# A change to a kernel

A Trainium2 kernel in Tile. Each change is traced through the code before it is run; then its result is given, and at the end why.

## The inputs

From the reference program:

~~~python
D_MODEL = 1024
BATCH = 1
SEQ = 1024
DEPTH = 2
HEAD_DIM = 64
N_HEADS = D_MODEL // HEAD_DIM
HEADS_A = 3 * N_HEADS // 8
HEADS_B = N_HEADS // 4
KV_HEADS_B = HEADS_B // 2
HEADS_C = N_HEADS - HEADS_A - HEADS_B
DILATED_PAIRS = ((128, 1), (512, 4), (2048, 16))
WINDOW_B = 128
MLSTM_CHUNK = 64
CONV_WIDTH = 5
FORGET_BIAS_LO = 3.0
FORGET_BIAS_HI = 6.0
N_BUCKETS = 32
REL_MAX_DIST = 1024
D_FF = -(-8 * D_MODEL // (3 * 256)) * 256
PLE_DIM = 256
EPS = 1e-6
NEG = -1e30
COL_SIZES = (HEADS_A * HEAD_DIM,) * 3 + (HEADS_B * HEAD_DIM, KV_HEADS_B * HEAD_DIM, KV_HEADS_B * HEAD_DIM) + (HEADS_C * HEAD_DIM,) * 4 + (4 * HEADS_C,)
D_IN = sum(COL_SIZES)
kernel_name = "hybrid_dilated_swa_mlstm_encoder"
_drawn_inputs = setup_inputs
def setup_inputs(seed: int = 0) -> dict:
    key = jax.random.key(seed)
    ks = jax.random.split(key, 16)
    f32 = jnp.float32
    def nrm(k, shape, s):
        return jax.random.normal(k, shape, f32) * s
    fb = jnp.linspace(FORGET_BIAS_LO, FORGET_BIAS_HI, HEADS_C, dtype=f32)
    zb = jnp.zeros((HEADS_C,), f32)
    return {
        'x': nrm(ks[0], (BATCH, SEQ, D_MODEL), 1.0),
        'p': nrm(ks[1], (DEPTH, BATCH, SEQ, PLE_DIM), 1.0),
        'rel_bias': nrm(ks[2], (N_BUCKETS, HEADS_A + HEADS_B), 0.2),
        'attn_norm': 1.0 + nrm(ks[3], (DEPTH, D_MODEL), 0.05),
        'w_in': nrm(ks[4], (DEPTH, D_MODEL, D_IN), D_MODEL ** -0.5),
        'qk_conv': nrm(ks[5], (DEPTH, CONV_WIDTH, 2 * HEADS_C * HEAD_DIM), CONV_WIDTH ** -0.5),
        'gate_bias': jnp.concatenate([zb, fb, zb, fb])[None] + nrm(ks[6], (DEPTH, 4 * HEADS_C), 0.1),
        'sink_logits': nrm(ks[7], (DEPTH, HEADS_B), 0.5),
        'mlstm_norm': 1.0 + nrm(ks[8], (DEPTH, HEADS_C * HEAD_DIM), 0.05),
        'w_out': nrm(ks[9], (DEPTH, D_MODEL, D_MODEL), D_MODEL ** -0.5),
        'ffn_norm': 1.0 + nrm(ks[10], (DEPTH, D_MODEL), 0.05),
        'w_up': nrm(ks[11], (DEPTH, D_MODEL, 2 * D_FF), D_MODEL ** -0.5),
        'w_down': nrm(ks[12], (DEPTH, D_FF, D_MODEL), D_FF ** -0.5),
        'ple_proj': nrm(ks[13], (DEPTH, PLE_DIM, D_MODEL), PLE_DIM ** -0.5),
        'ple_gate': nrm(ks[14], (DEPTH, D_MODEL, D_MODEL), D_MODEL ** -0.5),
        'final_norm': 1.0 + nrm(ks[15], (D_MODEL,), 0.05),
    }
def setup_inputs(seed=0):
    import zlib
    import numpy as np
    out = dict(_drawn_inputs(seed))
    spreads = {}
    factors = {'sink_logits': 64.0, 'rel_bias': 2.682}
    for name, (base, spread) in spreads.items():
        noise = np.random.default_rng([zlib.crc32(name.encode()), seed]).standard_normal(out[name].shape)
        drawn = base * np.exp(spread * noise) if base else spread * noise
        out[name] = __import__('jax').numpy.asarray(drawn.astype(out[name].dtype))
    for name, factor in factors.items():
        out[name] = (out[name] * factor).astype(out[name].dtype)
    return out
~~~

## The kernel

This version passes the check below. Parts that the changes do not touch are left out, as marked.

~~~python
import math
from contextlib import ExitStack
import numpy as np
import concourse.bass as bass
import concourse.tile as tile
from concourse import bacc as _bacc
from concourse import mybir
from concourse._compat import with_exitstack
from concourse.bass_utils import run_bass_kernel_spmd
from concourse.masks import make_identity
F32 = mybir.dt.float32
F32R = mybir.dt.float32r
AF = mybir.ActivationFunctionType
OP = mybir.AluOpType
AX = mybir.AxisListType
PSUM = bass.MemoryType.PSUM
DRAM = bass.MemoryType.DRAM
P = 128
S = 1024
D = 1024
DEPTH = 2
HD = 64
HA, HB, HC = 6, 4, 6
DFF = 2816
NFF = DFF // P
PLE = 256
NB = 32
EPS = 1e-6
NEG = -1e30
KT = D // P
NCH = S // P
GROUPS = ((64, 1, 1), (64, 4, 1), (128, 8, 2), (128, 1, 1))
FFN_CHUNKS = (8, 6, 6, 2)
NHEAD = 2
NLATE = 2
NIN = 26
def ap_of(base, dims, offset):
    return bass.AP(base.tensor, base.offset + offset, dims)
def mix(*streams):
    live = [[0.0, i, g, rate] for i, (g, rate) in enumerate(streams)]
# ... lines 41 to 55 left out
def drain(g):
    for _ in g:
        pass
class Trunk:
    def __init__(self, ctx, tc, t):
        self.tc, self.nc, self.t = tc, tc.nc, t
        ent = ctx.enter_context
        self.const = ent(tc.tile_pool(name="const", bufs=1))
        self.big = ent(tc.tile_pool(name="big", bufs=16))
        self.rhs = ent(tc.tile_pool(name="rhs", bufs=32))
        self.sm = ent(tc.tile_pool(name="sm", bufs=2))
        self.ps = ent(tc.tile_pool(name="ps", bufs=1, space=PSUM))
        self.dram = ent(tc.tile_pool(name="dram", bufs=1, space=DRAM))
# ... lines 69 to 77 left out
        self.hl = {}
    def nm(self, s):
        self.n += 1
        return f"{s}{self.n}"
    def slot(self, s, dt=F32):
        return self.big.tile([P, S], dt, tag="s4", name=self.nm(s))
    def aslot(self, s, dt=F32):
        return self.att.tile([P, S], dt, tag="a4", name=self.nm(s), bufs=7)
    def half(self, s, dt=F32):
        return self.sm.tile([P, 512], dt, tag="s2", name=self.nm(s), bufs=10)
    def bank(self, s, tag="a"):
        return self.ps.tile([P, 512], F32, tag=tag, name=self.nm(s), bufs=6 if tag == "a" else 2)
    def pairs(self, n, s, pool=None):
        pool = pool or self.rhs
        return [[tuple(pool.tile([P, 512], F32R, tag="hl", name=self.nm(s)) for _ in range(2)) for _ in range(2)]
                for _ in range(n)]
    def split(self, pair, src, cs=slice(0, 512)):
        nc = self.nc
        hi, lo = pair
        nc.scalar.copy(hi[:, cs], src)
        nc.vector.tensor_tensor(lo[:, cs], src, hi.bitcast(F32)[:, cs], OP.subtract)
    def plan(self, shape, *srcs):
        self.jobs.append((shape, srcs))
    def load(self, j):
        nc = self.nc
        while self.idma < len(self.jobs):
            shape, srcs = self.jobs[self.idma]
            if self.idma > j + (self.ahead if len(srcs) == 1 else 1):
                break
            n = math.prod(shape)
            ws = []
            for src in srcs:
                w = self.slot("wr")
                dst = w[:, :n]
                if len(shape) == 2:
                    dst = dst.rearrange("p (f c) -> p f c", f=shape[0])
                nc.sync.dma_start(dst, src)
                ws.append(w)
            self.raw[self.idma] = ws, n
            self.idma += 1
    def fetch(self, j, further=1):
        self.load(j)
        while self.isplit < len(self.jobs) and self.isplit <= j + further:
            if len(self.jobs[self.isplit][1]) > 1:
                break
            (w,), n = self.raw.pop(self.isplit)
            hl = self.wslot("wh", F32R), self.wslot("wl", F32R)
            self.split(hl, w[:, :n], slice(0, n))
            self.hl[self.isplit] = hl
            self.isplit += 1
    def factors(self, j, skip=0):
        nc = self.nc
        self.load(j)
        (a, b), _ = self.raw.pop(j)
        self.isplit = j + 1
        ops = self.hl[j] = []
        lo, hi = slice(0, 512), slice(512, 1024)
        def put(src):
            w = self.slot("wf", F32R)
            ops.append((w[:, lo], w[:, hi]))
            self.split(ops[-1], src)
        for cs in (lo, hi)[skip:]:
            put(a[:, cs])
            yield
        s1, s2 = (self.fs.tile([P, 512], F32, tag="s", name=self.nm("s")) for _ in range(2))
        nc.gpsimd.tensor_tensor(s1, b[:, lo], b[:, hi], OP.add)
        nc.gpsimd.tensor_tensor(s2, s1, a[:, lo], OP.subtract)
        put(s2)
        yield
        put(s1)
        yield
        nc.gpsimd.tensor_tensor(s2, a[:, hi], s2, OP.subtract)
        put(s2)
        yield
        nc.gpsimd.tensor_tensor(s1, a[:, lo], b[:, lo], OP.subtract)
        put(s1)
        yield
        put(b[:, hi])
    def take(self, further=1):
        j = self.njob
        self.njob += 1
        self.fetch(j, further)
        return self.hl.pop(j)
    def product(self, hl, rhs, hf, ps, c0=0):
        nc = self.nc
        hi, lo = hl
        n = len(rhs)
        for k, r in enumerate(rhs):
            rh, rl = r[hf]
            ks = slice(c0 + k * P, c0 + k * P + P)
            nc.tensor.matmul(ps, hi[:, ks], rh, start=k == 0, stop=False)
            nc.tensor.matmul(ps, hi[:, ks], rl, start=False, stop=False)
            nc.tensor.matmul(ps, lo[:, ks], rh, start=False, stop=k == n - 1)
            if k < n - 1:
                yield 650.0
    def dense(self, rhs, halves, *evacs, after=None, tag="d"):
        hls = [self.take(int(e is evacs[-1] and len(evacs) == 1)) for e in evacs]
        for hf in halves:
            for i, evac in enumerate(evacs):
                ps = self.bank("pd", tag)
                yield from self.product(hls[i], rhs, hf, ps)
                if after is not None:
                    after()
                    after = None
                evac(hf, slice(hf * 512, hf * 512 + 512), ps)
                yield 650.0
    def setup(self):
        nc, t, c = self.nc, self.t, self.const
        self.ident = c.tile([P, P], F32, name="ident")
        make_identity(nc, self.ident)
        one = self.half("one")[:, 0:P]
        nc.vector.memset(one, 1.0)
        self.ones = c.tile([P, P], F32R, name="ones")
        nc.vector.tensor_copy(self.ones, one)
        self.eps = c.tile([P, 1], F32, name="eps")
        nc.vector.memset(self.eps, EPS)
        self.g = c.tile([P, 5, KT], F32, name="gains")
        nc.sync.dma_start(self.g, t["norms"])
        self.convw = c.tile([P, DEPTH, 6, 5], F32, name="convw")
        nc.sync.dma_start(self.convw, t["convw"])
        self.mnorm = c.tile([P, DEPTH, 3], F32, name="mnorm")
        nc.sync.dma_start(self.mnorm, t["mnorm"])
        nc.vector.tensor_scalar(self.mnorm, self.mnorm, 0.5, None, OP.mult)
        self.gbias = c.tile([64, DEPTH, 2], F32, name="gbias")
        nc.sync.dma_start(self.gbias, t["gbias"])
        self.sink = c.tile([P, DEPTH * HB], F32, name="sink")
        nc.sync.dma_start(self.sink, ap_of(t["sink"], [[0, P], [1, DEPTH * HB]], 0))
        self.nsink = c.tile([P, DEPTH * HB], F32, name="nsink")
        nc.vector.tensor_scalar(self.nsink, self.sink, -1.0, None, OP.mult)
    def tables(self):
        nc, t = self.nc, self.t
        n = 4 * (HA + HB)
        self.vecd = self.dram.tile([4, HA + HB, 512], F32, name="vecd")
        self.vrep = self.dram.tile([4, HA + HB, P, 512], F32, name="vrep")
        rb, oh, mk, rbr, ohr = (self.rhs.tile([P, 512], dt, tag="hl", name=self.nm("tb")) for dt in (F32, F32, F32, F32R, F32R))
        nc.sync.dma_start(oh, t["onehot"])
        nc.gpsimd.memset(rb[:, :n], 0.0)
        for g in range(4):
            nc.sync.dma_start(rb[g * NB : g * NB + NB, g * (HA + HB) : (g + 1) * (HA + HB)], t["rel_bias"])
        nc.sync.dma_start(mk[:n], t["bandmask"])
        nc.gpsimd.tensor_copy(ohr, oh)
        nc.vector.tensor_copy(rbr[:, :n], rb[:, :n])
        nc.vector.tensor_tensor(rbr[:, n : 2 * n], rb[:, :n], rbr[:, :n].bitcast(F32), OP.subtract)
        ps = self.bank("pv")
        for i in range(2):
            nc.tensor.matmul(ps[:n], rbr[:, i * n : i * n + n], ohr, start=i == 0, stop=i == 1)
        nc.vector.tensor_tensor(mk[:n], ps[:n], mk[:n], OP.add)
        nc.sync.dma_start(self.vecd.rearrange("g h c -> (g h) c"), mk[:n])
    def copies(self):
        nc = self.nc
        for g in range(4):
            h0, nh = (HA, HB) if g == 3 else (0, HA)
            nc.sync.dma_start(self.vrep[g, h0 : h0 + nh], ap_of(self.vecd, [[512, nh], [0, P], [1, 512]], (g * (HA + HB) + h0) * 512))
    def scratch(self):
        self.xd = self.dram.tile([KT, P, S], F32, name="xd")
        self.ud = self.dram.tile([3, S, HA * 66], F32, name="ud")
        self.yd = self.dram.tile([S, (HA + HC) * HD], F32, name="yd")
        self.sgd = self.dram.tile([3, P, S], F32, name="sgd")
        self.gd = self.dram.tile([NFF, P, S], F32, name="gd")
        self.md = self.dram.tile([64, S], F32, name="md")
        self.ad = self.dram.tile([64, NCH], F32, name="ad")
    def toeplitz(self, dst, g, h0, nh, width, shift, rows):
        src = ap_of(self.vrep, [[511, rows], [P * 512, nh], [1, width]], (g * (HA + HB) + h0) * P * 512 + shift)
        self.nc.sync.dma_start(dst, src)
    def squares(self, acc, xs, k):
        nc = self.nc
        a = acc[k % 2]
        if k < 2:
            nc.scalar.activation(a, xs, AF.Square)
        else:
            sq = self.half("sq")
            nc.scalar.activation(sq, xs, AF.Square)
            (nc.gpsimd if k in (2, 4) else nc.vector).tensor_tensor(a, a, sq, OP.add)
    def rsqrt(self, r, v, t, scale):
        nc = self.nc
        nc.scalar.activation(r, v, AF.Ln, scale=scale, bias=self.eps)
        nc.vector.tensor_scalar(t, v, -0.5 * scale, -0.5 * EPS, OP.mult, OP.add)
        nc.scalar.activation(r, r, AF.Exp, scale=-0.5)
        nc.vector.tensor_tensor(t, t, r, OP.mult)
        nc.vector.tensor_tensor(t, t, r, OP.mult)
        nc.vector.scalar_tensor_tensor(r, t, 1.5, r, OP.add, OP.mult)
    def logs(self):
        self.tc.keep_in_program_order(self.nc.scalar.preload_act_table_set("natural_log_exp_and_others"))
    def rstd(self, acc):
        nc = self.nc
        ps = self.bank("pn")
        for i, a in enumerate(acc):
            hl = self.half("ah", F32R), self.half("al", F32R)
            self.split(hl, a)
            nc.tensor.matmul(ps, self.ones, hl[0], start=i == 0, stop=False)
            nc.tensor.matmul(ps, self.ones, hl[1], start=False, stop=i == 1)
        r, t = self.half("rs"), self.half("rt")
        self.rsqrt(r, ps, t, 1.0 / D)
        return r
    def normalise(self, x, gi, acc, h, hf):
        return lambda: self.normed(x, gi, self.rstd(acc), h, hf)
    def normed(self, x, gi, r, h, hf):
        nc = self.nc
        cs = slice(hf * 512, hf * 512 + 512)
        for k in range(KT):
            y = self.half("ny")
            h[k][hf] = tuple(self.rhs.tile([P, 512], F32R, tag="hl", name=self.nm("h")) for _ in range(2))
            hi, lo = h[k][hf]
            nc.vector.scalar_tensor_tensor(y, x[k][:, cs], self.g[:, gi, k : k + 1], r, OP.mult, OP.mult)
            nc.scalar.copy(hi, y)
            if k % 2:
                nc.gpsimd.tensor_tensor(lo, y, hi.bitcast(F32), OP.subtract)
            else:
                nc.vector.tensor_tensor(lo, y, hi.bitcast(F32), OP.subtract)
    def ev_copy(self, dst, scale=None):
        nc = self.nc
        def f(hf, cs, ps):
            if scale is None:
                nc.scalar.copy(dst[:, cs], ps)
            else:
                nc.scalar.activation(dst[:, cs], ps, AF.Copy, scale=scale)
        return f
    def tokens(self, tl, g, T):
        if g == 0:
            return tl[:, T * P : T * P + P]
        if g == 1:
            return tl.rearrange("p (n r) -> p r n", r=4)[:, T // 2, (T % 2) * P : (T % 2) * P + P]
        return tl.rearrange("p (n r) -> p r n", r=8)[:, T, :]
    def values(self, vt, g, dst):
        nc = self.nc
        for i in range(2):
            ps = self.bank("pvt")
            for j in range(4):
                nc.tensor.transpose(ps[:, j * P : j * P + P], self.tokens(vt, g, 4 * i + j), self.ident)
            src = ps.rearrange("p (t h d) -> p t h d", t=4, h=2)
            if i:
                nc.scalar.copy(dst[:, 4:8, :, 0:64], src)
            else:
                nc.vector.tensor_copy(dst[:, 0:4, :, 0:64], src)
    def pipe(self, units, stages, lag):
        n = len(units)
        for i in range(n + lag[-1]):
            for s in range(len(stages) - 1, -1, -1):
                u = i - lag[s]
                if 0 <= u < n:
                    r = stages[s](units[u])
                    while r is None:
                        yield None
                        r = stages[s](units[u])
                    yield r
    def group_a(self, z):
# ... lines 324 to 326 left out
        def begin(p):
# ... lines 328 to 334 left out
            va = self.att.tile([P, 3, NCH, 2, 65], F32, tag="va", name=self.nm("va"), bufs=2)
            nc.gpsimd.memset(va[:, :, :, :, 64:65], 1.0)
            vt = z.pop(("v", p))
            for g in range(3):
                self.values(vt, g, va[:, g])
            st["b", p], st["v", p] = (b0, b1), va
        def bias(p, g, T, e):
            b0, b1 = st["b", p]
            if g == 0:
                return b0[:, 512 + e * P : 640 + e * P] if T == 7 else b0[:, e * 256 : e * 256 + 256]
            if g == 1:
                o = e * 384 + (0 if T % 2 else P)
                return b1[:, o : o + 256]
            return b0[:, 768 + e * P : 896 + e * P]
        def score(u):
# ... lines 350 to 357 left out
            us = self.sm.tile([P, 2, 66], F32, tag="us", name=self.nm("us"), bufs=6)
            wide = P if g == 2 or (g == 0 and T == 7) else 256
            pss = [self.bank("psc") for _ in range(2)]
            for e in range(2):
                hp = slice(e * 64, e * 64 + 64)
                qt, kt = q[hp], k[hp]
                o = pss[e][:, :wide]
                if g == 0 and T == 7:
                    nc.tensor.matmul(o[0:64], qt[:, 960:1024], kt[:, 896:1024], start=True, stop=True)
                    nc.tensor.matmul(o[64:128], qt[:, 0:64], kt[:, 0:128], start=True, stop=True)
                elif g == 0:
                    nc.tensor.matmul(o, qt[:, 64 + T * P : 192 + T * P], kt[:, T * P : T * P + 256], start=True, stop=True)
                elif g == 1:
                    keys = kt.rearrange("p (n r) -> p r n", r=4)[:, T // 2, :]
                    nc.tensor.matmul(o, self.tokens(qt, 1, T), keys, start=True, stop=True)
# ... lines 373 to 384 left out
        def flip(u):
            pr, wide, us = st[u]
            pt = self.bank("ppt")
            n = 2 * wide
            for b in range(n // P):
                nc.tensor.transpose(pt[:, b * P : b * P + P], pr[:, b * P : b * P + P], self.ident)
            pT = self.half("pT")
            nc.scalar.copy(pT[:, :wide], pt[:, :wide])
            nc.vector.tensor_copy(pT[:, wide:n], pt[:, wide:n])
            st[u] = (pT, wide, us)
            return 109.0 * (n // P)
# ... lines 396 to 428 left out
    def combine_a(self):
        nc = self.nc
        def join(T, w, u):
            nc.vector.reciprocal(w[:, 3], u[:, :, 64])
            y = self.half("ya")
            nc.vector.tensor_tensor(y[:, :384].rearrange("p (h d) -> p h d", d=HD), u[:, :, 0:64],
                                    w[:, 3].unsqueeze(2).broadcast_to([P, HA, HD]), OP.mult)
            nc.sync.dma_start(self.yd[T * P : T * P + P, 0:384], y[:, :384])
        last = None
        for T in range(NCH):
# ... lines 439 to 444 left out
            w = self.sm.tile([P, 4, HA], F32, tag="w3", name=self.nm("w3"))
# ... lines 446 to 460 left out
    def group_b(self, li, z, yT):
# ... lines 462 to 464 left out
        def begin():
            bs = [self.aslot("b") for _ in range(2)]
            for i in range(2):
                self.toeplitz(bs[i][:, :768].rearrange("p (h w) -> p h w", h=2), 3, HA + 2 * i, 2, 384, 127, P)
            va = self.att.tile([P, 3, NCH, 2, 65], F32, tag="va", name=self.nm("va"), bufs=2)[:, 0]
            nc.gpsimd.memset(va[:, :, :, 64:65], 1.0)
            self.values(z.pop("vb"), 0, va)
            st["b"], st["v"] = bs, va
        def span(T):
            t0 = max(T - 1, 0)
            return t0, min(T + 2, NCH) - t0
        def score(u):
# ... lines 477 to 481 left out
            if h == 0:
                st["m", T] = self.sm.tile([P, HB], F32, tag="mb", name=self.nm("mb"), bufs=4)
# ... lines 484 to 497 left out
        def flip(u):
# ... lines 499 to 506 left out
            if h % 2:
                nc.scalar.copy(pT[:, :n], pt[:, :n])
            else:
                nc.vector.tensor_copy(pT[:, :n], pt[:, :n])
            st[u] = pT
            return 109.0 * nt
        def weigh(u):
# ... lines 514 to 522 left out
            if h == HB - 1:
# ... lines 524 to 530 left out
                nc.vector.tensor_tensor(y[:, :256].rearrange("p (h d) -> p h d", d=HD), pv[:, :, 0:64],
                                        mb.unsqueeze(2).broadcast_to([P, HB, HD]), OP.mult)
                st["y", T] = y
            return 213.0 * nt
        def turn(u):
# ... lines 536 to 540 left out
            for f in range(2):
                nc.tensor.transpose(pt[:, f * P : f * P + P], y[:, f * P : f * P + P], self.ident)
            cs = slice((T % 4) * P, (T % 4) * P + P)
            for f in range(2):
                self.split(yT[6 + f][T // 4], pt[:, f * P : f * P + P], cs)
            if T == NCH // 2 - 1:
                z["y0"] = True
            return 218.0
        yield from self.pipe(units, (score, flip, weigh, turn), (0, 2, 4, 7))
    def turn(self, li, yT):
        nc = self.nc
        for i in range(2):
            ys = []
            for j in range(4):
                y = self.slot("yr")
                nc.sync.dma_start(y[:, :768], self.yd[(4 * i + j) * P : (4 * i + j) * P + P])
                yc = y[:, 384:768].rearrange("p (h d) -> p h d", d=HD)
                nc.vector.tensor_tensor(yc, yc, self.rc[:, 4 * i + j].unsqueeze(2).broadcast_to([P, HC, HD]), OP.mult)
                ys.append(y)
            for f in range(6):
                if f >= 3:
                    sg = self.half("sg")
                    nc.sync.dma_start(sg, self.sgd[f - 3][:, i * 512 : i * 512 + 512])
                pt = self.bank("pyt")
                for j in range(4):
                    nc.tensor.transpose(pt[:, j * P : j * P + P], ys[j][:, f * P : f * P + P], self.ident)
                if f >= 3:
                    nc.vector.scalar_tensor_tensor(sg, pt, self.mnorm[:, li, f - 3 : f - 2], sg, OP.mult, OP.mult)
                    self.split(yT[f][i], sg)
                else:
                    self.split(yT[f][i], pt)
                yield 436.0
    def conv(self, li, j, z):
        nc = self.nc
        a = self.slot("cv")
        w = self.convw[:, li, j]
        nc.vector.tensor_scalar(a, z, w[:, 2:3], None, OP.mult)
        for i in (0, 1, 3, 4):
            s = i - 2
            lo, hi = max(0, -s), min(S, S - s)
            nc.vector.scalar_tensor_tensor(a[:, lo:hi], z[:, lo + s : hi + s], w[:, i : i + 1], a[:, lo:hi], OP.mult, OP.add)
        th = self.slot("th")
        nc.scalar.activation(th, a, AF.Tanh, scale=0.5)
        nc.vector.scalar_tensor_tensor(a, th, 1.0, a, OP.add, OP.mult)
        return a
    def gates(self, li, ig, fg):
        nc = self.nc
        R = 64
        b, m, u = self.aslot("gb"), self.aslot("gm"), self.aslot("gu")
        q1, q2 = self.aslot("q1"), self.aslot("q2")
        c3 = lambda x: x.rearrange("p (c t) -> p c t", t=P)
        nc.gpsimd.memset(q1[:R], 1.0)
        nc.gpsimd.memset(c3(q1)[0:32, :, 0:1], 0.0)
        nc.gpsimd.memset(c3(q1)[32:64, :, P - 1 : P], 0.0)
        nc.vector.tensor_scalar(ig[:R], ig[:R], self.gbias[:, li, 0:1], None, OP.add)
        nc.vector.tensor_scalar(fg[:R], fg[:R], self.gbias[:, li, 1:2], None, OP.add)
        nc.scalar.activation(u[:R], fg[:R], AF.Abs)
        self.logs()
        yield 1500.0
        nc.scalar.activation(u[:R], u[:R], AF.Exp, scale=-1.0)
        nc.scalar.activation(u[:R], u[:R], AF.Ln, bias=1.0)
        yield 2500.0
        lf = fg
        nc.vector.scalar_tensor_tensor(lf[:R], fg[:R], 0.0, u[:R], OP.min, OP.subtract)
        for r0, st in ((0, 1), (32, -1)):
            rr = slice(r0, r0 + 32)
            def v(x):
                return x[rr] if st == 1 else x[rr, ::-1]
            nc.vector.tensor_tensor_scan(v(b), v(q1), v(lf), 0.0, OP.mult, OP.add)
            nc.vector.tensor_tensor_scan(v(m), v(lf), v(ig), 0.0, OP.add, OP.max)
            yield 3000.0
        ex = self.sm.tile([64, 3, NCH], F32, tag="gex", name=self.nm("gex"), bufs=1)
# ... lines 613 to 615 left out
        nc.vector.tensor_copy(mp[32:64, 0 : NCH - 1], c3(m)[32:64, 1:NCH, 0])
        nc.scalar.activation(q2[64:128], m[:R], AF.Exp, scale=-1.0)
        nc.vector.tensor_tensor(q2[:R], ig[:R], b[:R], OP.subtract)
        yield 2500.0
        nM = m
        nc.vector.tensor_tensor(nM[:R], b[:R], m[:R], OP.subtract)
        nc.sync.dma_start(self.md, nM[:R])
        yield 2500.0
# ... lines 624 to 634 left out
        self.cols = self.sm.tile([P, NCH, 4, 2, HC], F32, tag="cols", name=self.nm("cols"), bufs=1)
        for i, q in enumerate((q1, q2)):
            for n in range(2):
# ... lines 638 to 642 left out
                for j in range(2):
                    nc.scalar.copy(self.cols[:, 4 * n : 4 * n + 4, 2 * i + j], src[:, :, j, :, 0:HC])
        self.alt = self.sm.tile([P, 2, 3, NCH], F32, tag="alt", name=self.nm("alt"), bufs=1)
        for o in range(2):
            for d in range(2):
                nc.sync.dma_start(self.alt[o * 64 : o * 64 + 64, d], ap_of(self.ad, [[0, 64], [2 * NCH, 3], [1, NCH]], (32 * d + o) * NCH))
    def group_c(self, li, va, q, k):
        nc = self.nc
        cols = self.cols
        self.rc = self.sm.tile([P, NCH, HC], F32, tag="rc", name=self.nm("rc"), bufs=1)
        st = self.att.tile([P, NCH, 3, 2, 65], F32, tag="va", name=self.nm("cst"), bufs=2)
        nc.gpsimd.memset(st[:, 0, :, 0], 0.0)
        nc.gpsimd.memset(st[:, NCH - 1, :, 1], 0.0)
        def local(c, d):
            pk = self.bank("pk")
            for f in range(3):
                nc.tensor.transpose(pk[:, f * P : f * P + P], k[f][:, c * P : c * P + P], self.ident)
            ke = self.half("ke")
            nc.vector.tensor_tensor(ke[:, :384].rearrange("p (h d) -> p h d", d=HD), pk[:, :384].rearrange("p (h d) -> p h d", d=HD),
                                    cols[:, c, 1, d].unsqueeze(2).broadcast_to([P, HC, HD]), OP.mult)
            return ke
        def advance(c, d, ke):
            pl = self.bank("pl")
            for p in range(3):
                nc.tensor.matmul(pl[:, p * 130 : p * 130 + 130], ke[:, p * P : p * P + P],
                                 va[:, p, c].rearrange("p h d -> p (h d)"), start=True, stop=True)
            n = c + 1 - 2 * d
            new, old = st[:, n, :, d], st[:, c, :, d]
            nc.vector.tensor_tensor(new, old, self.alt[:, d, :, c : c + 1].broadcast_to([P, 3, 65]), OP.mult)
            pv = pl[:, :390].rearrange("p (a e x) -> p a e x", a=3, e=2)
            for o in range(2):
                hp = slice(o * 64, o * 64 + 64)
                nc.vector.tensor_tensor(new[hp], new[hp], pv[hp, :, o], OP.add)
# ... lines 676 to 688 left out
        def decay(c):
            e = [self.aslot("ee")[:, : HC * P].rearrange("p (h t) -> p h t", t=P) for _ in range(2)]
            for d in range(2):
                sg = 1 - 2 * d
                nc.sync.dma_start(e[d], ap_of(self.md, [[0, P], [S, HC], [1, P]], 32 * d * S + c * P))
                nc.vector.tensor_tensor(e[d], e[d], cols[:, c, 2, d].unsqueeze(2).broadcast_to([P, HC, P]), OP.add)
                nc.gpsimd.affine_select(out=e[d], in_=e[d], pattern=[[0, HC], [sg, P]], compare_op=OP.is_ge, fill=NEG,
                                        base=0, channel_multiplier=-sg)
                nc.scalar.activation(e[d], e[d], AF.Exp)
            keep["e", c] = e
            return 1.0
        def score(c):
            e = keep["e", c]
            cs = slice(c * P, c * P + P)
            for i in range(2):
# ... lines 704 to 708 left out
                for d in range(2):
                    ev = e[d][:, i::2]
                    nc.vector.scalar_tensor_tensor(ev, sv, 1.0 / 32, ev, OP.mult, OP.mult)
            it = self.aslot("it")[:, : HC * 130].rearrange("p (h d x) -> p h d x", d=2, x=65)
            for i in range(2):
                ps = self.bank("psi")
                hp = slice(i * 64, i * 64 + 64)
                for j in range(3):
                    nc.tensor.matmul(ps[:, j * 130 : j * 130 + 130], q[j][hp, cs],
                                     st[hp, c, j].rearrange("p d x -> p (d x)"), start=True, stop=True)
                pv = ps[:, :390].rearrange("p (h d x) -> p h d x", h=3, d=2)
                for d in range(2):
                    nc.vector.scalar_tensor_tensor(it[:, i::2, d], pv[:, :, d], 1.0 / 32,
                                                   cols[:, c, 0, d, i::2].unsqueeze(2).broadcast_to([P, 3, 65]), OP.mult, OP.mult)
            keep["p", c] = it
            return 2600.0
        def weigh(c):
# ... lines 726 to 731 left out
            den = self.sm.tile([P, HC, 2], F32, tag="den", name=self.nm("den"))
            dv = it[:, :, :, 64]
            nc.vector.scalar_tensor_tensor(den, dv, -1.0, dv, OP.mult, OP.max)
            nc.vector.tensor_tensor(den, den, cols[:, c, 3].rearrange("p d h -> p h d"), OP.max)
            nc.vector.reciprocal(den, den)
            hv = it[:, :, :, 0:64]
            nc.vector.tensor_tensor(hv, hv, den.unsqueeze(3).broadcast_to([P, HC, 2, HD]), OP.mult)
            y = self.half("yc")
            yv = y[:, :384].rearrange("p (h d) -> p h d", d=HD)
            nc.gpsimd.tensor_tensor(yv, hv[:, :, 0], hv[:, :, 1], OP.add)
            sq = self.half("ysq")
            nc.scalar.activation(sq[:, :384], y[:, :384], AF.Square)
# ... lines 744 to 751 left out
    def plan_all(self):
        t = self.t
        for li in range(DEPTH):
            for f in range(NIN):
                self.plan((S,), t["w_in"][li, f])
            for f in range(KT):
                self.plan((768,), t["w_out"][li, f, :, 0:768])
            for i in range(2):
                self.plan((4, 256), t["w_out"][li, 4 * i : 4 * i + 4, :, 768:1024].rearrange("f p c -> p f c"))
            for f in range(NFF):
                self.plan((S,), t["w_up"][li, f], t["w_up"][li, NFF + f])
            f0 = 0
            for n in FFN_CHUNKS:
                c0, c1 = f0 * P, (f0 + n) * P
                if n > 2:
                    for o in range(KT):
                        self.plan((n * P,), t["w_down"][li, o, :, c0:c1])
                else:
                    for i in range(2):
                        self.plan((4, 256), t["w_down"][li, 4 * i : 4 * i + 4, :, c0:c1].rearrange("f p c -> p f c"))
                f0 += n
            for _ in range(2):
                for f in range(KT):
                    self.plan((S,), t["ple_gate"][li, f])
    def mixers(self, li, h, after, yT, x):
        nc = self.nc
        hs = (0, 1)
        z = {}
        def plain(*names, new=self.slot, after=None):
            tl = [new("z") for _ in names]
            yield from self.dense(h, hs, *[self.ev_copy(a, 0.125 if n[0] == "q" else None) for a, n in zip(tl, names)], after=after)
            z.update(zip(names, tl))
        drain(plain(("v", 0), ("q", 0), ("k", 0), new=self.aslot, after=after))
        def project():
            for p in (1, 2):
                for n in "vqk":
                    yield from plain((n, p))
            ig, fg = self.aslot("ig"), self.aslot("fg")
            def evg(hf, cs, ps):
                nc.scalar.copy(ig[0:64, cs], ps[0:64])
                nc.scalar.copy(fg[0:64, cs], ps[64:128])
            yield from self.dense(h, hs, evg)
            z["gates"] = (ig, fg)
            while ("q", 2) in z and ("v", 2) in z:
                yield None
            vc = self.att.tile([P, 3, NCH, 2, 65], F32, tag="va", name=self.nm("vc"), bufs=2)
            nc.gpsimd.memset(vc[:, :, :, :, 64:65], 1.0)
            for j in range(3):
                yield from plain("vt")
                yield 650.0
                self.values(z.pop("vt"), 0, vc[:, j])
            z["vc"] = vc
            out = []
            for j in range(6):
                yield from plain("zc")
                out.append(self.conv(li, j, z.pop("zc")))
            z["kc"], z["qc"] = out[:3], out[3:]
            for j in range(3):
                tl = self.slot("sg")
                def evo(hf, cs, ps):
                    nc.scalar.activation(tl[:, cs], ps, AF.Tanh, scale=0.5)
                    nc.vector.tensor_scalar(tl[:, cs], tl[:, cs], 1.0, None, OP.add)
                    nc.sync.dma_start(self.sgd[j][:, cs], tl[:, cs])
                yield from self.dense(h, hs, evo)
            yield from plain("vb")
            for n in ("kb", "qb0", "qb1"):
                yield from plain(n)
        def side():
            while "gates" not in z:
                yield None
            yield from self.gates(li, *z.pop("gates"))
            z["cols"] = True
            while "ua" not in z:
                yield None
            yield from self.combine_a()
        def attend():
            yield from self.group_a(z)
            z["ua"] = True
            while "qc" not in z or "cols" not in z:
                yield None
            yield from self.group_c(li, z["vc"], z["qc"], z["kc"])
            z["done"] = True
        mix((attend(), 1.0), (project(), 1.0), (side(), 1.0))
        for _ in range(KT):
            yT.append([tuple(self.rhs.tile([P, 512], F32R, tag="hl", name=self.nm("y")) for _ in range(2)) for _ in range(2)])
        drain(self.turn(li, yT))
        src = self.t["x"] if li == 0 else self.xd
        acc = self.half("acc"), self.half("acc")
        rt, norm, hl = {}, [], []
        def stream(f):
            xt = self.slot("x")
            nc.sync.dma_start(xt, src[f])
            x.append(xt)
        def add(f, hf, ps):
            cs = slice(hf * 512, hf * 512 + 512)
            nc.vector.tensor_tensor(x[f][:, cs], x[f][:, cs], ps, OP.add)
        def rest(f, hf, acc):
            cs = slice(hf * 512, hf * 512 + 512)
            ps = self.bank("pd")
            yield from self.product(hl[f // 4], yT[6:], hf, ps, (f % 4) * 256)
            add(f, hf, ps)
            nc.sync.dma_start(self.xd[f][:, cs], x[f][:, cs])
            self.squares(acc, x[f][:, cs], f)
            yield 650.0
        def first():
# ... lines 857 to 861 left out
            for f in range(KT - NLATE, KT):
                stream(f)
                late.append(self.take(int(f < KT - 1)))
            self.wslot = self.slot
            hl.extend((self.take(), self.take(0)))
            def lates(hf):
                for i, w in enumerate(late):
                    ps = self.bank("pd", "d")
                    yield from self.product(w, yT[:6], hf, ps)
                    add(KT - NLATE + i, hf, ps)
                    yield 650.0
                    for _ in range(2):
                        if norm:
                            next(norm[0], None)
            yield from lates(0)
            while "y0" not in z:
                yield None
            self.logs()
            for f in range(KT):
                yield from rest(f, 0, acc)
            norm.append(self.right(x, 2 * li + 1, lambda: self.rstd(acc), rt))
            yield from lates(1)
        mix((self.group_b(li, z, yT), 1.0), (first(), 1.0))
        return acc, rt, norm[0], rest
    def layer(self, li, h, after):
        nc, t, tc = self.nc, self.t, self.tc
        yT, x = [], []
        with tc.tile_pool(name=f"att{li}", bufs=1) as self.att:
            acc, rt, norm, rest = self.mixers(li, h, after, yT, x)
        fill = self.factors(self.njob)
        next(fill), next(fill)
        acc = self.half("acc"), self.half("acc")
        for f in range(KT):
            drain(rest(f, 1, acc))
            next(norm, None)
        drain(norm)
        del yT, rest
        with tc.tile_pool(name=f"fs{li}", bufs=2) as self.fs, tc.tile_pool(name=f"ffn{li}", bufs=24) as gp:
            return self.feed(li, x, acc, rt, gp, fill)
    def right(self, x, gi, r, rt, gp=None):
        nc = self.nc
        r = r()
        hf = int(gp is not None)
        cs = slice(hf * 512, hf * 512 + 512)
        h0, h1 = slice(0, 512), slice(512, 1024)
        K2 = KT // 2
        def put(name, src, k, pool=self.rhs, eng=nc.vector):
            hi, lo = (pool.tile([P, 512], F32R, tag="hl", name=self.nm("r")) for _ in range(2))
            nc.scalar.copy(hi, src)
            eng.tensor_tensor(lo, src, hi.bitcast(F32), OP.subtract)
            rt.setdefault(name, []).append((hi, lo))
        def norm(k):
            xs = x[k][:, cs]
            nc.vector.scalar_tensor_tensor(xs, xs, self.g[:, gi, k : k + 1], r, OP.mult, OP.mult)
# ... lines 916 to 941 left out
    def part(self, w, right):
        nc = self.nc
        hi, lo = w
        ps = self.bank("pd")
        for k, (rh, rl) in enumerate(right):
            ks = slice(k * P, k * P + P)
            nc.tensor.matmul(ps, hi[:, ks], rh, start=k == 0, stop=False)
            nc.tensor.matmul(ps, hi[:, ks], rl, start=False, stop=False)
            nc.tensor.matmul(ps, lo[:, ks], rh, start=False, stop=k == KT // 2 - 1)
        return ps
    def silu(self, g):
        self.tc.keep_in_program_order(self.nc.scalar.activation(g, g, AF.Silu))
    def head(self, ps):
        nc = self.nc
        g, u = self.half("g"), self.half("g")
        nc.scalar.copy(u, ps[0])
        nc.vector.tensor_tensor(g, u, ps[1], OP.add)
        return g, u
    def up(self, rt, f, ops, gu):
        nc = self.nc
        add = lambda out, a, b, op=OP.add: nc.vector.tensor_tensor(out, a, b, op)
# ... lines 963 to 972 left out
        ps = self.part(ops[3], rt["t3"])
# ... lines 974 to 977 left out
        for hf, (g, t) in enumerate(((g0, u), (g1, v))):
# ... lines 979 to 981 left out
    def feed(self, li, x, acc, rt, gp, fill):
        nc, t = self.nc, self.t
        hs = (0, 1)
        j0, after = self.njob, None
        self.njob += NFF
        ps = [self.part(w, rt[n]) for w, n in zip(self.hl[j0], ("b11", "b21"))]
        r = self.rstd(acc)
        heads = [self.head(ps)]
        for f in range(1, 1 + NHEAD):
            ops = []
            for cs in (slice(0, 512), slice(512, 1024)):
                a, hi, lo = (gp.tile([P, 512], dt, tag="hl", name=self.nm("wf")) for dt in (F32, F32R, F32R))
# ... lines 994 to 1001 left out
        for f in range(NFF):
# ... lines 1003 to 1011 left out
            drain(fill)
            del ops, gu
        rt.clear()
        def gather(f, pool, gs):
            g = self.pairs(1, "g", pool)[0]
            for hf in hs:
                gr = self.half("gr")
                nc.sync.dma_start(gr, self.gd[f][:, hf * 512 : hf * 512 + 512])
                self.split(g[hf], gr)
            gs.append(g)
        f0, gs = 0, []
        for i, n in enumerate(FFN_CHUNKS):
# ... lines 1024 to 1029 left out
            if n > 2:
                for o in range(KT):
                    if i == 0:
                        xt = self.slot("x")
                        nc.sync.dma_start(xt, self.xd[o])
                        x.append(xt)
                    def ev(hf, cs, ps):
                        nc.vector.tensor_tensor(x[o][:, cs], x[o][:, cs], ps, OP.add)
# ... lines 1038 to 1041 left out
                gs = nxt
        del nxt
        pp = self.pairs(PLE // P, "p", gp)
        for k in range(PLE // P):
            for hf in hs:
                pr = self.half("pr")
                nc.sync.dma_start(pr, t["p"][li, k, :, hf * 512 : hf * 512 + 512])
                self.split(pp[k][hf], pr)
        pw = self.pairs(2, "pw", gp)
        for i in range(4):
            pr = self.half("pr")
            nc.sync.dma_start(pr.rearrange("p (f c) -> p f c", f=2), t["ple_proj"][li, 2 * i : 2 * i + 2].rearrange("f p c -> p f c"))
            self.split(pw[i // 2][i % 2], pr)
        xp = [[None, None] for _ in range(KT)]
        hl = [self.take(), self.take()]
        for hf in hs:
            cs = slice(hf * 512, hf * 512 + 512)
            for o in range(KT):
                ps = self.bank("pd")
                drain(self.product(hl[o // 4], gs, hf, ps, (o % 4) * 256))
                nc.vector.tensor_tensor(x[o][:, cs], x[o][:, cs], ps, OP.add)
                xp[o][hf] = tuple(self.rhs.tile([P, 512], F32R, tag="hl", name=self.nm("xp")) for _ in range(2))
                self.split(xp[o][hf], x[o][:, cs])
        del gs, hl
        hn = [[None, None] for _ in range(KT)]
        for hf in hs:
            acc = self.half("acc"), self.half("acc")
            cs = slice(hf * 512, hf * 512 + 512)
            for f in range(KT):
                pe = self.bank("pe")
                drain(self.product(pw[f // 4][(f // 2) % 2], pp, hf, pe, (f % 2) * 256))
                def ev(hf, cs, ps):
                    tg = self.half("tg")
                    nc.scalar.activation(tg, ps, AF.Tanh, scale=0.5)
                    if f == KT - 1:
                        self.logs()
                    nc.vector.scalar_tensor_tensor(tg, tg, 1.0, pe, OP.add, OP.mult)
                    nc.vector.scalar_tensor_tensor(x[f][:, cs], tg, 0.5, x[f][:, cs], OP.mult, OP.add)
                    self.squares(acc, x[f][:, cs], f)
                    if li < DEPTH - 1:
                        if hf:
                            nc.sync.dma_start(self.xd[f], x[f])
                drain(self.dense(xp, (hf,), ev))
            if li < DEPTH - 1:
                after = self.normalise(x, 2 * li + 2, acc, hn, hf)
                if hf == 0:
                    after()
            else:
                for k in range(1, KT, 3):
                    nc.scalar.activation(x[k][:, cs], x[k][:, cs], AF.Copy, scale=self.g[:, 4, k : k + 1])
                r = self.rstd(acc)
                for k in range(KT):
                    if k % 3 == 1:
                        nc.gpsimd.tensor_tensor(x[k][:, cs], x[k][:, cs], r, OP.mult)
                    else:
                        nc.vector.scalar_tensor_tensor(x[k][:, cs], x[k][:, cs], self.g[:, 4, k : k + 1], r, OP.mult, OP.mult)
                    nc.sync.dma_start(self.out[k, :, cs], x[k][:, cs])
        return hn, after
    def trunk(self, out):
        nc, t = self.nc, self.t
        self.out = out
        self.scratch()
        x = [self.slot("x") for _ in range(KT)]
        self.plan_all()
        for hf in range(2):
            cs = slice(hf * 512, hf * 512 + 512)
            for k in range(KT):
                nc.sync.dma_start(x[k][:, cs], t["x"][k, :, cs])
            self.load(-2 + 2 * hf)
            if hf == 0:
                self.setup()
                self.fetch(-1)
        self.logs()
        h = [[None, None] for _ in range(KT)]
        for hf in range(2):
            acc = self.half("acc"), self.half("acc")
            for k in range(KT):
                self.squares(acc, x[k][:, hf * 512 : hf * 512 + 512], k)
            norm = self.normalise(x, 0, acc, h, hf)
            if hf == 0:
                norm()
                self.tables()
        del x
        def after():
            norm()
            self.copies()
        for li in range(DEPTH):
            h, after = self.layer(li, h, after)
@with_exitstack
def trunk_kernel(ctx, tc, t, out):
    Trunk(ctx, tc, t).trunk(out)
def bucket_table():
    half_b = NB // 2
    exact = half_b // 2
    onehot = np.zeros((4, NB, 512), np.float32)
    mask = np.full((4, 512), NEG, np.float32)
    for g, (half, dil, step) in enumerate(GROUPS):
        for rel in range(-255, 256):
            if abs(rel) > half or rel % step:
                continue
            n = abs(rel * dil)
            large = exact + int(np.float32(np.log(np.float32(max(n, 1)) / np.float32(exact))) / math.log(1024 / exact) * (half_b - exact))
            b = (half_b if rel > 0 else 0) + (n if n < exact else min(large, half_b - 1))
            onehot[g, b, rel + 255] = 1.0
            mask[g, rel + 255] = 0.0
    return onehot, mask
def lay_weight(w):
    l, kk, ff = w.shape
    return np.ascontiguousarray(
        w.reshape(l, kk // P, P, ff // P, P).transpose(0, 3, 2, 1, 4).reshape(l, ff // P, P, kk))
def layout(x, p, rel_bias, attn_norm, w_in, qk_conv, gate_bias, sink_logits, mlstm_norm, w_out, ffn_norm, w_up, w_down,
           ple_proj, ple_gate, final_norm):
    a = lambda v: np.asarray(v, np.float32)
    x, p, w_in, gate_bias = a(x), a(p), a(w_in), a(gate_bias)
    qa, ka, va, qb, kb, vb, qc, kc, vc, oc, gc = np.split(w_in, np.cumsum([384, 384, 384, 256, 128, 128, 384, 384, 384, 384]), axis=2)
    qb = np.concatenate([qb[:, :, h * 64 : h * 64 + 64] for h in (0, 2, 1, 3)], axis=2)
    gw = np.zeros((DEPTH, D, P), np.float32)
# ... lines 1159 to 1167 left out
    return {
        "x": np.ascontiguousarray(x[0].T).reshape(KT, P, S),
        "p": np.ascontiguousarray(p[:, 0].transpose(0, 2, 1)).reshape(DEPTH, PLE // P, P, S),
        "rel_bias": a(rel_bias),
        "norms": np.ascontiguousarray(np.stack([an[:, 0], fn[:, 0], an[:, 1], fn[:, 1], col(final_norm)[:, 0]], axis=1)),
        "w_in": lay_weight(np.concatenate(
            [w[:, :, i * P : i * P + P] for i in range(3) for w in (va, qa, ka)] + [gw, vc, kc, qc, oc, vb, kb, qb], axis=2)),
# ... lines 1175 to 1186 left out
def kernel(**inputs):
    arrays = layout(**inputs)
    nc = _bacc.Bacc("TRN2", target_bir_lowering=False, num_devices=1)
    t = {k: nc.dram_tensor(k, v.shape, mybir.dt.from_np(v.dtype), kind="ExternalInput").ap() for k, v in arrays.items()}
    out = nc.dram_tensor("out_0_dram", (KT, P, S), F32, kind="ExternalOutput").ap()
    with tile.TileContext(nc) as tc:
        trunk_kernel(tc, t, out)
    r = run_bass_kernel_spmd(nc, [arrays], core_ids=[0])
    y = np.asarray(r.results[0]["out_0_dram"])
    return np.ascontiguousarray(y.reshape(D, S).T).reshape(1, S, D)
~~~

## The check

Each version is built for the chip and then run in the instruction-level simulator with its race detector on. The run must end, and the outputs must be finite and agree with the reference within bounds. A version can fail by a data race, a semaphore race, a deadlock, NaN or inf, wrong values, a read of memory that it has not written, or a refusal by the build. The simulator fills memory that was never written with NaN and refuses most reads of bytes that still belong to an earlier tile. Tile gives a tile its slot at its first write; tiles of one tag take their slots in the order in which the code first writes them, while other ready work may be reordered; a deadlock over slots is found when the kernel is built.

## Change 1, to the kernel above

~~~diff
--- before.py
+++ after.py
@@ -191,8 +191,6 @@
         nc.vector.tensor_copy(self.ones, one)
         self.eps = c.tile([P, 1], F32, name="eps")
         nc.vector.memset(self.eps, EPS)
-        self.g = c.tile([P, 5, KT], F32, name="gains")
-        nc.sync.dma_start(self.g, t["norms"])
         self.convw = c.tile([P, DEPTH, 6, 5], F32, name="convw")
         nc.sync.dma_start(self.convw, t["convw"])
         self.mnorm = c.tile([P, DEPTH, 3], F32, name="mnorm")
@@ -287,7 +285,9 @@
     def ev_copy(self, dst, scale=None):
         nc = self.nc
         def f(hf, cs, ps):
-            if scale is None:
+            if self.r:
+                nc.vector.scalar_tensor_tensor(dst[:, cs], ps, scale or 1.0, self.r[hf], OP.mult, OP.mult)
+            elif scale is None:
                 nc.scalar.copy(dst[:, cs], ps)
             else:
                 nc.scalar.activation(dst[:, cs], ps, AF.Copy, scale=scale)
@@ -579,9 +579,10 @@
             s = i - 2
             lo, hi = max(0, -s), min(S, S - s)
             nc.vector.scalar_tensor_tensor(a[:, lo:hi], z[:, lo + s : hi + s], w[:, i : i + 1], a[:, lo:hi], OP.mult, OP.add)
-        th = self.slot("th")
-        nc.scalar.activation(th, a, AF.Tanh, scale=0.5)
-        nc.vector.scalar_tensor_tensor(a, th, 1.0, a, OP.add, OP.mult)
+        for cs in (slice(0, 512), slice(512, 1024)):
+            th = self.half("th")
+            nc.scalar.activation(th, a[:, cs], AF.Tanh, scale=0.5)
+            nc.vector.scalar_tensor_tensor(a[:, cs], th, 1.0, a[:, cs], OP.add, OP.mult)
         return a
     def gates(self, li, ig, fg):
         nc = self.nc
@@ -788,8 +789,11 @@
                     yield from plain((n, p))
             ig, fg = self.aslot("ig"), self.aslot("fg")
             def evg(hf, cs, ps):
-                nc.scalar.copy(ig[0:64, cs], ps[0:64])
-                nc.scalar.copy(fg[0:64, cs], ps[64:128])
+                for dst, p0 in ((ig, 0), (fg, 64)):
+                    if self.r:
+                        nc.vector.tensor_tensor(dst[0:64, cs], ps[p0 : p0 + 64], self.r[hf][p0 : p0 + 64], OP.mult)
+                    else:
+                        nc.scalar.copy(dst[0:64, cs], ps[p0 : p0 + 64])
             yield from self.dense(h, hs, evg)
             z["gates"] = (ig, fg)
             while ("q", 2) in z and ("v", 2) in z:
@@ -809,6 +813,9 @@
             for j in range(3):
                 tl = self.slot("sg")
                 def evo(hf, cs, ps):
+                    if self.r:
+                        nc.vector.tensor_tensor(tl[:, cs], ps, self.r[hf], OP.mult)
+                        ps = tl[:, cs]
                     nc.scalar.activation(tl[:, cs], ps, AF.Tanh, scale=0.5)
                     nc.vector.tensor_scalar(tl[:, cs], tl[:, cs], 1.0, None, OP.add)
                     nc.sync.dma_start(self.sgd[j][:, cs], tl[:, cs])
@@ -1087,9 +1094,9 @@
                 if hf == 0:
                     after()
             else:
+                r = self.rstd(acc)
                 for k in range(1, KT, 3):
                     nc.scalar.activation(x[k][:, cs], x[k][:, cs], AF.Copy, scale=self.g[:, 4, k : k + 1])
-                r = self.rstd(acc)
                 for k in range(KT):
                     if k % 3 == 1:
                         nc.gpsimd.tensor_tensor(x[k][:, cs], x[k][:, cs], r, OP.mult)
@@ -1101,32 +1108,46 @@
         nc, t = self.nc, self.t
         self.out = out
         self.scratch()
+        self.g = self.const.tile([P, 5, KT], F32, name="gains")
+        nc.sync.dma_start(self.g, t["norms"])
         x = [self.slot("x") for _ in range(KT)]
         self.plan_all()
+        self.load(-2)
         for hf in range(2):
             cs = slice(hf * 512, hf * 512 + 512)
             for k in range(KT):
                 nc.sync.dma_start(x[k][:, cs], t["x"][k, :, cs])
-            self.load(-2 + 2 * hf)
             if hf == 0:
                 self.setup()
                 self.fetch(-1)
+        self.load(0)
         self.logs()
         h = [[None, None] for _ in range(KT)]
-        for hf in range(2):
+        self.r = [None, None]
+        def split(hf):
+            cs = slice(hf * 512, hf * 512 + 512)
+            for k in range(KT):
+                y = self.half("ny")
+                nc.vector.tensor_scalar(y, x[k][:, cs], self.g[:, 0, k : k + 1], None, OP.mult)
+                h[k][hf] = tuple(self.rhs.tile([P, 512], F32R, tag="hl", name=self.nm("h")) for _ in range(2))
+                nc.scalar.copy(h[k][hf][0], y)
+                (nc.gpsimd if k % 2 else nc.vector).tensor_tensor(h[k][hf][1], y, h[k][hf][0].bitcast(F32), OP.subtract)
+        def scale(hf):
             acc = self.half("acc"), self.half("acc")
             for k in range(KT):
                 self.squares(acc, x[k][:, hf * 512 : hf * 512 + 512], k)
-            norm = self.normalise(x, 0, acc, h, hf)
-            if hf == 0:
-                norm()
-                self.tables()
-        del x
+            self.r[hf] = self.rstd(acc)
+        split(0)
         def after():
-            norm()
+            scale(0)
+            split(1)
+            scale(1)
+            x.clear()
+            self.tables()
             self.copies()
         for li in range(DEPTH):
             h, after = self.layer(li, h, after)
+            self.r = None
 @with_exitstack
 def trunk_kernel(ctx, tc, t, out):
     Trunk(ctx, tc, t).trunk(out)
~~~

### Trace

1. The hunks, in order.
- `setup`: the tile `self.g` and its DMA are removed.
- `ev_copy`: with `self.r` set, VectorE writes `dst[:, cs]` from PSUM `ps`, a constant and `self.r[hf]`.
- `conv`: `th` moves from one `s4` slot to two `s2` halves.
- `evg`: VectorE `tensor_tensor` into `dst[0:64]` from `ps[p0:p0+64]` and `self.r[hf][p0:p0+64]`, p0 = 0, 64.
- `evo`: VectorE multiplies `ps` by `self.r[hf]` into `tl`; Tanh then runs in place.
- `feed`: `rstd(acc)` moves above the ScalarE Copy scaling of x[1], x[4], x[7].
- `trunk`: `self.g` is loaded first; `load(-2)` and `load(0)` move; `split` writes gain-scaled `h` (tags `s2`, `hl`); `scale` keeps `self.r[hf]`, an `s2` tile; `tables` moves into `after`; `self.r = None` after each layer.

2. Gains and loads. `self.g` is written by the first DMA in `trunk`, before `split(0)` reads `self.g[:, 0, k:k+1]`. `load(-2)` uses `self.ahead`, `self.idma` and `self.jobs`, which `__init__` must set; those lines are left out. `plan_all()` precedes it, so jobs exist. Only the code position of the two loads changes.

3. Is `self.r[hf]` None at a first read? `[None, None]` is truthy, so the VectorE branch is taken in layer 0. In `dense`, for hf = 0, i = 0, `product` runs, then `after()`, then `evac`. `after` fills `r[0]` and `r[1]` and `h[k][1]`. So `r[0]` exists at the first evacuation and `h[k][1]` exists before the hf = 1 product. In layer 1 `self.r` is None and the old branches run on a normalised `hn`. Closed by the order `after()` then `evac(...)`.

4. Arithmetic. `rstd` sums squares over partitions with `self.ones`, so `r` is [P, 512], the same on every partition and one value per token column. `W.T @ (g*x*r)` equals `(W.T @ (g*x)) * r`, because columns of `ps` are tokens. The q scale 0.125 enters as `scale or 1.0`. `split` writes into `y`, leaving `x` intact for `squares`. The values agree.

5. Legality of the new VectorE operands. `ev_copy` and `evo` take one PSUM tensor and one SBUF tensor; the Trainium skill, "PSUM — Partial Sum Buffer", allows one PSUM tensor input per VectorE instruction. In `evg` with p0 = 64, both inputs start at partition 64 and only `r` lies in SBUF. The Trainium skill, "VectorE: DVE Perf Modes", ties the quadrant hang and the start-partition refusal to SBUF inputs that start apart, which needs two of them. The output starts at partition 0; on an output shifted by 64 partitions for this instruction the Trainium skill does not say. This stays a minor open point.

6. `feed` reorder. `rstd(acc)` reads only `acc`, which `squares` has finished from unscaled `x[f]`. The Copy scaling writes `x[k]`, which `rstd` never touches. Closed.

7. `hl` tag, 32 slots. `split(0)` holds 16. In `after`, `split(1)` takes 16 more, total 32. `tables` then asks for `oh`, `rb`, `mk`, `ohr`, `rbr` through `self.rhs.tile([P, 512], dt, tag="hl", ...)`. That is 5 further slots. In the passing code `tables` ran at 16 held, total 21, and its tiles were done before `norm()` for hf = 1 needed the slots. Now the first write, the DMA into `oh`, comes after all 32 `h` tiles in code order and must wait for a release.

8. When does an `h` tile release? Every `self.dense(h, hs, ...)` in `project` reads all of `h[k][0]` and `h[k][1]`. The last reader is `plain("qb1")`, job 25 of `NIN = 26`. The hf = 0 tiles release after its first product. So `oh` cannot be written before the final projection of layer 0.

9. What waits on `tables`? `vecd` is written from `mk`; `copies` reads `vecd` into `vrep`; `toeplitz` reads `vrep`. In `group_a.begin`, `b0, b1` are the bias tiles for pair p. Their fill lines (328 to 334) are left out; the printed `copies` fills `vrep` for g = 0..2 over `HA` heads, and `bias` slices `b0`, `b1` by g. Group A's scores therefore depend on `tables`, and so on `qb1`'s matmuls.

10. Does `qb1` depend on group A in turn? `project` first writes `vc` on tag `va` (`bufs=2`) by `nc.gpsimd.memset(vc[:, :, :, :, 64:65], 1.0)`, after `while ("q", 2) in z and ("v", 2) in z`. `("v", 2)` is popped in `begin(2)`, after that function's memset of its `va`. The line that pops `("q", 2)` is left out. Either way `va` for p = 0 and p = 1 are written earlier, since pair 2 follows them. They hold both slots until group A's weighting reads finish. So `vc` waits on group A for p = 0.

11. Following the chain. `self.values(z.pop("vt"), 0, vc[:, j])` transposes into two tag `a` banks and copies them into `vc`; the copies wait for the `vc` slot. The chain does not need them. `begin(2)` needs a third `va` slot, so `vt` for p = 2, `q`, `k` for p = 1, 2, and the three `vt` stay held in `s4`. That is 5 + 3 = 8 of 16, plus 6 `conv` results that group C reads only after group A: 14. Next come `vb`, `kb`, `qb0`, which wait for group B, and each job needs a raw `wr` slot ahead of its product. The `z` tile for `qb0` comes before `qb1`'s in tag order. `qb0`'s hf = 0 and hf = 1 products fill both `d` banks with no destination for evacuation. `qb1`'s product then has no bank.

12. The cycle: `oh` waits for an `h` slot, `h` waits for `qb1`'s product, that waits for `s4` and `d` slots, those wait for group A, and group A waits for `vrep`, which waits for `oh`. No reordering of ready work frees a slot in it.

13. `s2` tag, 10 slots. `r[0]` and `r[1]` now stay held through all of layer 0's projections, leaving 8. `scale(1)` needs 2 `acc`, 4 `ah`/`al` released in turn, `rs` and `rt`, next to `r[0]`: at most 9. `conv` adds a short-lived `th`. With group A's `pr` and `pT` and group C's tiles the peak rises; those lines are partly left out, so a second slot cycle here is possible but not shown.

14. Races. All new accesses are tile accesses whose ordering Tile derives, the in-place Tanh on `tl` included: VectorE write, ScalarE read and write, VectorE add, DMA.

15. Weighing. Values and operand rules hold in steps 3 to 6. The `hl` overflow of steps 7 to 12, 37 tiles against 32 slots with release tied to work that needs the tables, holds on every schedule and ranks first. The partition shift of step 5 and the `s2` pressure of step 13 rank below. The forecast is a deadlock over slots, found at build.

Verdict before the run: it deadlocks (chance of passing: 7 in 100).

### Result

The version deadlocked.

~~~text
DeadlockException: Deadlock detected!
Tile va516_2188 (needed by I-2189, InstMemset from kernel.py::336) is waiting for a slot of tag 'va' of pool 'att0' (bufs=2); all of that tag's slots are held by va116_527, va319_1377.
Tile gex2770_13734 (needed by I-13735, InstMemset from kernel.py::615) is waiting for a slot of tag 'gex' of pool 'sm' (bufs=1); all of that tag's slots are held by gex476_2055.
Tile tb104_366 (needed by I-370, InstDMACopy from kernel.py::211) is waiting for a slot of tag 'hl' of pool 'rhs' (bufs=32); all of that tag's slots are held by h16_140, h17_141, h19_146, h20_147, h22_152, h23_153, h25_158, h26_159, h28_164, h29_165, h31_170, h32_171, h34_176, h35_177, h37_182, h38_183, h65_274, h66_275, h68_280, h69_281, h71_286, h72_287, h74_292, h75_293, h77_298, h78_299, h80_304, h81_305, h83_310, h84_311, h86_316, h87_317.
Tile pd532_2245 (needed by I-2246, InstMatmult from kernel.py::168) is waiting for a slot of tag 'd' of pool 'ps' (bufs=2); all of that tag's slots are held by pd399_1735, pd420_1829.
If the tiles on a line above must be live at the same time, raise bufs= for their tag or give some of them another tag.
  line 1213, in kernel: with tile.TileContext(nc) as tc:
~~~

## Trying a fix

Steps 7 to 12 found it: `tb104_366` is the tile of the `oh` load, waiting on `hl` with all 32 slots held by `h16_140` through `h87_317`; `va516_2188` and `pd532_2245` are the chain's `va` and `d` ends. `tables` must precede `split(1)`.

~~~diff
--- before.py
+++ after.py
@@ -840,4 +840,5 @@
             z["done"] = True
         mix((attend(), 1.0), (project(), 1.0), (side(), 1.0))
+        self.r = None
         for _ in range(KT):
             yT.append([tuple(self.rhs.tile([P, 512], F32R, tag="hl", name=self.nm("y")) for _ in range(2)) for _ in range(2)])
@@ -1139,4 +1140,5 @@
             self.r[hf] = self.rstd(acc)
         split(0)
+        self.tables()
         def after():
             scale(0)
@@ -1144,9 +1146,7 @@
             scale(1)
             x.clear()
-            self.tables()
             self.copies()
         for li in range(DEPTH):
             h, after = self.layer(li, h, after)
-            self.r = None
 @with_exitstack
 def trunk_kernel(ctx, tc, t, out):
~~~

`tables` now peaks at 16 + 5 = 21 `hl` slots and releases its five before `split(1)` needs 32 in all. `copies` still follows it. The last reads of `self.r` are in layer 0's projections, so its two `s2` slots are free before `feed`, whose three heads alone take six. The remaining risk is `s2` during layer 0's projections, with eight slots left for group A, group C and `conv`; it likely suffices, since those tiles are short-lived. Chance of passing: 80 in 100.

The patched version passed the check.

The run confirms that the version with all the hunks passes in the simulator; it was not run on a chip. It cures the fault for the check and gives up only the change's late place for `tables`. "must precede `split(1)`" is too strong: the message also offers more `bufs` or another tag. The `self.r` hunk was not tested alone, so the run does not show that it was needed, and the forecast's `s2` guess rests on left-out lines of groups A and C.

## Why change 1 failed

A tile waits until a slot of its tag is released, and tiles of one tag are first written in code order. So a block that the last readers of the held tiles wait for, through data or through slots, cannot queue behind a tag that those tiles fill. Before the change, `tables` was written while only the hf = 0 tiles were held, and its own tiles depend on no projection, so they were released for the later `h` tiles.

On a chip. The build stops while the instructions are being ordered, so no program exists and nothing reaches a chip.

The trace in hindsight. The forecast was right, by the real cause: step 7 decided it, and steps 8 and 9 carry the cycle. Step 11 is false in "`qb0`'s hf = 0 and hf = 1 products fill both `d` banks": the holders pd399 and pd420 are numbered below va516, the `va` tile of `begin(2)`, and the waiter pd532 just above it, while `qb0` comes near the end of `project`, after the `vt`, `zc`, `sg`, `vb` and `kb` projections; the stall is far earlier. Its `s4` count rested on left-out lines, as did step 9's bias fill and step 2's `__init__`. The message lists no wait on `s4`, so that link of step 12 is not borne out. It does list a projection that waits on `d`, but not why pd399 and pd420 stay held, so the link from `d` to group A is inferred. The patched version keeps the `evg` partition shift (step 5) and holds the `self.r` tiles through layer 0's projections (step 13): both clear the build and the simulator.

To carry over. When a change moves a block that allocates tiles of a shared tag, count the tiles of that tag that are written before it and not yet released against `bufs`. If they leave too few slots for the block, check whether their last readers depend on the moved block's output, through data or through the slots of other tags.
